# A change to a kernel

A Trainium2 kernel in raw Bass. Each change is traced through the code before it is run; then its result is given, and at the end why.

## The inputs

From the reference program:

~~~python
D_MODEL = 2048
BATCH = 1
SEQ = 256
DEPTH = 2
N_MIXERS = 4
EPS = 1e-6
SSM_D_INNER = 2 * D_MODEL
SSM_HEAD_DIM = 64
SSM_N_HEADS = SSM_D_INNER // SSM_HEAD_DIM
SSM_N_GROUPS = 8
SSM_HEADS_PER_GROUP = SSM_N_HEADS // SSM_N_GROUPS
SSM_D_STATE = 128
SSM_CONV = 4
SSM_CHUNK = 128
SSM_CONV_DIM = SSM_D_INNER + 2 * SSM_N_GROUPS * SSM_D_STATE
SSM_IN_DIM = SSM_D_INNER + SSM_CONV_DIM + SSM_N_HEADS
NSA_N_HEADS = 16
NSA_HEAD_DIM = D_MODEL // NSA_N_HEADS
NSA_KV_GROUPS = 4
NSA_HEADS_PER_GROUP = NSA_N_HEADS // NSA_KV_GROUPS
NSA_KV_DIM = NSA_KV_GROUPS * NSA_HEAD_DIM
NSA_CMP_STRIDE = 16
NSA_CMP_BLOCK = 2 * NSA_CMP_STRIDE
NSA_CMP_HIDDEN = 256
NSA_SEL_BLOCK = 64
NSA_TOP_N = 16
NSA_WINDOW = 512
NSA_Q_BLOCK = 32
NSA_IN_DIM = NSA_N_HEADS * NSA_HEAD_DIM + 6 * NSA_KV_DIM + 3 * NSA_N_HEADS
NSA_FORCE = 1e4
GDN_QK_HEADS = 16
GDN_V_HEADS = 32
GDN_HEAD_DIM = 128
GDN_KEY_DIM = GDN_QK_HEADS * GDN_HEAD_DIM
GDN_VAL_DIM = GDN_V_HEADS * GDN_HEAD_DIM
GDN_CONV = 4
~~~

The reference program's inputs, by name, type and shape:

~~~text
x: float32 [1, 256, 2048]
mix_norm: float32 [2, 2048]
ffn_norm: float32 [2, 2048]
ssm_w_in: float32 [1, 2048, 10304]
ssm_conv_w: float32 [1, 4, 6144]
ssm_conv_b: float32 [1, 6144]
ssm_dt_bias: float32 [1, 64]
ssm_a_log: float32 [1, 64]
ssm_d: float32 [1, 64]
ssm_norm: float32 [1, 4096]
ssm_w_out: float32 [1, 4096, 2048]
nsa_w_in: float32 [1, 2048, 5168]
nsa_q_norm: float32 [1, 128]
nsa_k_norm: float32 [1, 128]
nsa_cmp_pos: float32 [1, 32, 128]
nsa_cmp_k_w1: float32 [1, 4096, 256]
nsa_cmp_k_w2: float32 [1, 256, 128]
nsa_cmp_v_w1: float32 [1, 4096, 256]
nsa_cmp_v_w2: float32 [1, 256, 128]
nsa_w_out: float32 [1, 2048, 2048]
gdn_w_in: float32 [0, 2048, 12352]
gdn_conv_w: float32 [0, 4, 8192]
gdn_a_log: float32 [0, 32]
gdn_dt_bias: float32 [0, 32]
gdn_norm: float32 [0, 128]
gdn_w_out: float32 [0, 4096, 2048]
sgu_w_in: float32 [0, 2048, 8192]
sgu_norm: float32 [0, 4096]
sgu_w_s: float32 [0, 16, 128, 128]
sgu_b_s: float32 [0, 16, 128]
sgu_w_out: float32 [0, 4096, 2048]
ffn_w_gu: float32 [2, 2048, 11264]
ffn_conv_w: float32 [2, 3, 5632]
ffn_conv_b: float32 [2, 5632]
ffn_w_down: float32 [2, 5632, 2048]
~~~

## The kernel

This version passes the check below. Parts that the changes do not touch are left out, as marked.

~~~python
from contextlib import ExitStack
import numpy as np
import concourse.bass as bass
from concourse import mybir
P = 128
T = 256
L = 128
D_TILES = 2048 // P
RING = 4
UNIT = 8
EPS = 1e-6
GROUPS = 8
GH = 8
HD = 64
XT_G = 4
HEADS = GROUPS * GH
S_TILES = XT_G * GROUPS
FFN_TILES = 5632 // P
KVG = 4
HPG = 4
NCMP = T // 16 - 1
CMP_L = 32
CMP_N = 2 * KVG * NCMP
CMP_PAD = T - CMP_N
NEG = -1e30
# ... lines 26 to 32 left out
CONST = {}
_at = 0
for _name, _n in (("mix_norm", 2 * D_TILES), ("ffn_norm", 2 * D_TILES), ("ssm_conv_w", 6 * GROUPS * 4),
                  ("ssm_conv_b", 6 * GROUPS), ("ssm_d", S_TILES), ("ssm_norm", S_TILES),
                  ("ffn_conv_w", 2 * FFN_TILES * 3), ("ffn_conv_b", 2 * FFN_TILES), ("q_norm", 1),
                  ("k_norm", 1), ("pos", CMP_L)):
    CONST[_name] = _at
# ... lines 40 to 46 stand in the diff
        self.cuts = UNITS_OF[blocks]
        self.units = tiles * len(self.cuts)
# ... lines 49 to 69 stand in the diff
            return (on or ctx).enter_context(nc.sbuf_tensor(name, shape, dt))
        def sem(name):
            return ctx.enter_context(nc.semaphore(name))
        raw = sb("raw", [P, RING, UNIT * P])
        w_hi = sb("w_hi", [P, RING, UNIT * P], F32R)
        w_lo = sb("w_lo", [P, RING, UNIT * P], F32R)
        resid = sb("resid", [P, D_TILES, T])
        xn = sb("xn", [P, D_TILES, 2 * T], F32R)
        cst = sb("cst", [P, N_CONST])
        ones = sb("ones", [P, P])
# ... lines 80 to 88 left out
        with ExitStack() as st:
            y_ssm = sb("y_ssm", [P, S_TILES, 2 * T], F32R, st)
# ... lines 91 to 93 left out
            xdt = sb("xdt", [P, 2, XT_G * P], F32, st)
            xw = sb("xw", [P, XT_G * P], F32, st)
            sbt = sb("sbt", [P, 3 * L], F32, st)
            wcum = sb("wcum", [P, GH, 2, L], F32, st)
            cex = sb("cex", [P, GH, L], F32, st)
            yz = sb("yz", [P, XT_G, T], F32, st)
            grs = sb("grs", [P, T], F32, st)
            xpad = sb("xpad", [P, 3 + T], F32, st)
            cv = sb("cv", [P, T], F32, st)
# ... lines 103 to 108 stand in the diff
            gcv = sb("gcv", [P, T], F32, st)
            gact = sb("gact", [P, T], F32, st)
            up = sb("up", [P, T], F32, st)
        with ExitStack() as st:
            with ExitStack() as st2:
                cin = [sb(f"cin{i}", [P, CMP_L * CMP_N + CMP_PAD], F32R, st2) for i in range(2)]
            o_nsa = sb("o_nsa", [P, D_TILES, 2 * T], F32R, st)
            kv = sb("kv", [P, 24, T], F32, st)
            q = sb("q", [P, D_TILES, T], F32, st)
# ... lines 118 to 143 left out
            krc = sb("krc", [P, KVG * NCMP], F32, st)
            q_st, qsq = q[:, 0:HPG], q[:, HPG:2 * HPG]
            prs = [pr2[:, 0], pr2[:, 1], q[:, 13:16].rearrange("p a t -> p (a t)").rearrange("p (b n) -> p b n", b=2)]
# ... lines 147 to 155 stand in the diff
        unit_split = sem("unit_split")
        unit_used = sem("unit_used")
        cross_copied = sem("cross_copied")
        tile_out = sem("tile_out")
        x_landed = [sem(f"x_landed{c}") for c in range(4)]
        consts_landed = sem("consts_landed")
# ... lines 162 to 167 stand in the diff
        raw_sum = sem("raw_sum")
        out_stored = sem("out_stored")
        dt_abs, dt_exp, dt_step = sem("dt_abs"), sem("dt_exp"), sem("dt_step")
        a_exp, cum_ready, ncum_ready = sem("a_exp"), sem("cum_ready"), sem("ncum_ready")
        wend_ready, cum_stored, tk_formed, tk_ready = sem("wend_ready"), sem("cum_stored"), sem("tk_formed"), sem("tk_ready")
# ... lines 173 to 179 left out
        yn_ready, y_rounded, y_ready = sem("yn_ready"), sem("y_rounded"), sem("y_ready")
        gpad_set, gconv_begun, gtap, gate_act = sem("gpad_set"), sem("gconv_begun"), sem("gtap"), sem("gate_act")
        h_formed, hid_rounded, hid_ready = sem("h_formed"), sem("hid_rounded"), sem("hid_ready")
# ... lines 183 to 194 left out
        o_done, pt1_ready, o_rounded, o_ready = sem("o_done"), sem("pt1_ready"), sem("o_rounded"), sem("o_ready")
        def loop(eng, first, n, body):
            if n > first:
                body(first)
            if n - first == 2:
                body(first + 1)
            elif n - first > 2:
                with eng.Fori(first + 1, n) as i:
                    body(i)
# ... lines 204 to 213 left out
        def norm_weight(n, m):
            at = CONST["ffn_norm" if n % 2 else "mix_norm"] + n // 2 * D_TILES
            return cst[:, bass.ds(m + at, 1)]
        def is_body(i, n):
            return isinstance(i, int) and i == n
        def q_bodies(eng, body, attend):
            body(0)
            body(1)
            with eng.Fori(2, KVG) as g:
                body(g)
            for v in range(8):
                attend(KVG - 1, v)
        block = ctx.enter_context(nc.Block())
# ... lines 227 to 241 stand in the diff
                load(ph[name])
            p = ph["down1"]
            def store(m):
                sp.wait_ge(tile_out, p.tile0 + 1 + m)
                sp.dma_start(out[:, m], resid[:, m]).then_inc(out_stored, 16)
            loop(sp, 0, D_TILES, store)
            sp.wait_ge(out_stored, 16 * D_TILES)
        @block.scalar
        def _(act):
            for c in range(4):
                act.dma_start(resid[:, 4 * c:4 * c + 4], x_in[:, 4 * c:4 * c + 4]).then_inc(x_landed[c], 16)
            act.dma_start(cst[:], consts_in).then_inc(consts_landed, 16)
            act.dma_start(hc[:], head_in).then_inc(consts_landed, 16)
            def round_unit(c, n, i=0, step=0):
                if not n:
                    return
                w, slot = c + i * step, c % RING
                act.wait_ge(raw_landed[slot], (c // RING + 1) * 16 + i * (step * 16 // RING))
                if c >= RING:
                    act.wait_ge(unit_used, w - RING + 1)
# ... lines 262 to 269 stand in the diff
                act.wait_ge(ssum_done, n + 1)
                act.activation(rstd[:], ps[2][:, 0:T], ACT.Sqrt, scale=1.0 / (D_TILES * P), bias=eps[:, 0:1]).then_inc(std_ready, 1)
            def stream_norm(n, scratch):
                act.wait_ge(ssum_done, n + 1)
                act.activation(rstd[:], ps[2][:, 0:T], ACT.Sqrt, scale=1.0 / (D_TILES * P), bias=eps[:, 0:1]).then_inc(std_ready, 1)
                for k in range(4):
                    act.wait_ge(norm_y, 4 * n + k + 1)
                    act.activation(xn[:, 4 * k:4 * k + 4, 0:T], scratch[k % 2][:], ACT.Copy).then_inc(xn_rounded, 1)
            for w in range(RING):
                round_unit(w, unit_sizes[w])
            act.wait_ge(eps_set, 1)
            act.wait_ge(consts_landed, 32)
            stream_norm(0, norm_a)
            def dt_body(i, nxt):
                p = ph["dt"]
                round_unit(p.unit0 + RING, nxt[0])
                round_unit(p.unit0 + RING + 1, nxt[1])
                take_cross(p, 0, 0)
                act.activation(hc[:, 1:2], hc[:, 1:2], ACT.Exp).then_inc(a_exp, 1)
                act.wait_ge(tile_out, 1)
# ... lines 290 to 299 stand in the diff
                act.wait_ge(tile_out, p.tile0 + k + 1 + g * p.per_body)
                act.wait_ge(conv_act, n)
                act.activation(cv[:], xpad[:, 3:3 + T], ACT.Identity, scale=cst[:, bass.ds(n * 4 + (CONST["ssm_conv_w"] + 3), 1)],
                               bias=cst[:, bass.ds(n + CONST["ssm_conv_b"], 1)]).then_inc(conv_begun, 1)
# ... lines 304 to 312 left out
            def z_silu(g, t):
                act.wait_ge(tile_out, ph["ssm"].tile0 + 7 + t + g * ph["ssm"].per_body)
                act.activation(sz[:, t], sz[:, t], ACT.Silu).then_inc(z_act, 1)
            def scan_sbt(g):
                act.wait_ge(turned, g + 1)
                act.activation(sbt[:], ps[4][:, 0:3 * L], ACT.Copy).then_inc(sbt_ready, 1)
            def scan_ecum(g):
                act.wait_ge(cum_landed, 32 * (g + 1))
                act.activation(cex[:], cex[:], ACT.Exp).then_inc(ecum_ready, 1)
            DECAY_HEADS = (range(0, 2), range(2, 5), range(5, 8))
            def scan_decay(g, half):
                act.wait_ge(cum_masked, g + 1)
                for h in DECAY_HEADS[half]:
                    for c in range(2):
                        last = act.activation(wcum[:, h, c], wcum[:, h, c], ACT.Exp, bias=tk[:, 2 + c, bass.ds(g * GH + h, 1)])
                last.then_inc(decay_ready, 1)
# ... lines 329 to 334 left out
            def scan_std(g):
                act.wait_ge(gss_done, g + 1)
                act.activation(grs[:], ps[4][:, 0:T], ACT.Sqrt, scale=1.0 / (XT_G * P), bias=eps[:, 0:1]).then_inc(gstd_ready, 1)
            def scan_round(g):
                act.wait_ge(yn_ready, g + 1)
                act.activation(y_ssm[:, bass.ds(g * XT_G, XT_G), 0:T], yz[:], ACT.Copy).then_inc(y_rounded, 1)
            def ssm_body(g, nxt, scan=True):
                p = ph["ssm"]
                for v in range(p.body):
# ... lines 344 to 346 left out
                    round_unit(p.unit0 + RING + v, nxt[v], g, p.body)
                    if v % 2 and v == DECAY_ENDS and scan:
                        scan_decay(g - 1, 2)
                    if v % 2:
                        if 1 <= k <= 6:
                            conv_silu(g, k - 1)
                        take_cross(p, g, k)
                    elif k >= 7:
                        z_silu(g, k - 7)
                    if scan:
# ... lines 357 to 363 stand in the diff
            DECAY_ENDS = 5
            SCAN_ACT = ((1, scan_sbt), (3, scan_ecum), (3, lambda g: scan_decay(g, 0)), (4, lambda g: scan_decay(g, 1)),
                        (6, scan_state), (12, scan_square), (15, scan_std), (17, scan_round))
            p = ph["ssm"]
            ssm_body(0, (p.sizes * 3)[RING:], scan=False)
# ... lines 369 to 390 stand in the diff
            def ffn(l, p_gu, p_down):
                def body(j, nxt):
                    jj = j + l * FFN_TILES
                    for v in range(4):
                        round_unit(p_gu.unit0 + RING + v, nxt[v], j, 4)
                        if v == 0 and is_body(j, 0):
                            stream_std(1 + 2 * l)
                        if v == 1:
                            take_cross(p_gu, j, 0)
                        if v == 2:
                            act.wait_ge(tile_out, p_gu.tile0 + 1 + 2 * j)
                            act.wait_ge(gate_act, jj)
                            act.activation(gcv[:], gpad[:, 2:2 + T], ACT.Identity,
                                           scale=cst[:, bass.ds(j * 3 + (CONST["ffn_conv_w"] + 3 * l * FFN_TILES + 2), 1)],
                                           bias=cst[:, bass.ds(j + (CONST["ffn_conv_b"] + l * FFN_TILES), 1)]).then_inc(gconv_begun, 1)
# ... lines 406 to 415 left out
            out_tiles(ph["ssm_out"], 1)
# ... lines 417 to 485 left out
            def attend(G, v):
                if v == 0:
                    act.wait_ge(qss_done, G + 1)
                    act.wait_ge(exp_done, HPG * G)
                    act.activation(rq[:], ps[6][:, 0:2 * HPG].rearrange("p (c h) -> p c h", c=2), ACT.Sqrt,
                                   bias=eps[:, 1:2]).then_inc(qstd_ready, 1)
                if 1 <= v <= 4:
                    exps(G, v - 1)
                if 3 <= v <= 6:
                    pt0_copy(G, v - 3)
                if v >= 5:
                    o_round(G, v - 5)
                if v == 7:
                    o_round(G, 3)
            def q_body(g):
                p = ph["q"]
                for v in range(p.body):
# ... lines 503 to 507 left out
                    elif v == 1:
                        act.wait_ge(kcmp_done, 1)
                        act.activation(kcsq, ps[6][:, 0:KVG * NCMP], ACT.Square).then_inc(ksq_ready, 1)
                    elif v == 3:
                        act.wait_ge(kss_done, 2)
                        act.activation(krc[:], ps[6][:, P:P + KVG * NCMP], ACT.Sqrt, scale=1.0 / P,
                                       bias=eps[:, 0:1]).then_inc(kstd_ready, 1)
            q_bodies(act, q_body, attend)
            out_tiles(ph["nsa_out"], 3)
            ffn(1, ph["gu1"], ph["down1"])
# ... lines 518 to 529 stand in the diff
                    kb = k0 + b
                    hi, lo = w_hi[:, slot, b * P:(b + 1) * P], w_lo[:, slot, b * P:(b + 1) * P]
                    if kb:
                        pe.matmul(acc[:, n:2 * n], lo, x[:, kb, 0:n], start=False, stop=False)
                    mm = pe.matmul(acc[:, 0:2 * n], hi, x[:, kb, 0:2 * n], start=(kb == 0), stop=(kb == p.blocks - 1))
                    if kb == 0:
                        mm = pe.matmul(acc[:, n:2 * n], lo, x[:, kb, 0:n], start=False, stop=False)
                mm.then_inc(unit_used, 1)
            def cmp_unit(p, v):
                k, x, slot, acc = v // 4, cin[v // 8], (p.unit0 + v) % RING, bank(p, v // 4)
                if v % 4 == 0:
                    pe.wait_ge(tile_out, p.tile0 + k - 1)
                pe.wait_ge(unit_split, p.unit0 + v + 1)
                n = KVG * NCMP
                for b in range(UNIT):
                    kb = (v % 4) * UNIT + b
                    hi, lo = w_hi[:, slot, b * P:(b + 1) * P], w_lo[:, slot, b * P:(b + 1) * P]
                    xs = x[:, kb * CMP_N:kb * CMP_N + T]
                    wide = T if kb else T + n
                    if kb:
                        pe.matmul(acc[:, n:n + T], lo, xs, start=False, stop=False)
                    mm = pe.matmul(acc[:, 0:wide], hi, x[:, kb * CMP_N:kb * CMP_N + wide], start=(kb == 0), stop=(kb == p.blocks - 1))
                    if kb == 0:
# ... lines 553 to 559 stand in the diff
                    if v < 2:
                        pe.wait_ge(xn_ready, 2 * v + 2 if n == 0 else XN_READY[n] - D_TILES // 2 * (1 - v))
                    gemm_unit(p, 0, v, xn)
                    if v == 0 and n:
                        stream_norm(n)
            def gemm(p, x, first=0, n=T):
                def body(i):
                    for v in range(p.body):
# ... lines 568 to 574 stand in the diff
                pe.wait_ge(ncum_ready, 1)
                pe.wait_ge(wend_ready, 1)
                for a, src in enumerate((wcum[0:HEADS, 4, 0], wcum[0:HEADS, 4, 1], wcum[0:HEADS, 6, 0], wcum[0:HEADS, 6, 1],
                                         wcum[0:HEADS, 7, 0])):
                    mm = pe.transpose(ps[3][:, a * HEADS:(a + 1) * HEADS], src, ident[0:HEADS, 0:HEADS])
                mm.then_inc(tk_formed, 1)
            def scan_turn(g):
# ... lines 582 to 586 left out
                for c in range(2):
                    cut = slice(c * L, (c + 1) * L)
# ... lines 589 to 596 left out
            def scan_y(g):
# ... lines 598 to 600 left out
                for h in range(GH):
# ... lines 602 to 605 left out
                    mm = pe.matmul(y[:, L:T], xw[:, xh], cex[:, h], start=False, stop=True)
                mm.then_inc(y_done, 1)
            def scan_sumsq(g):
                pe.wait_ge(ysq_ready, g + 1)
                sq = xdt[:].rearrange("p c n -> p (c n)")
                for t in range(XT_G):
                    mm = pe.matmul(ps[4][:, 0:T], ones[:], sq[:, t * T:(t + 1) * T], start=(t == 0), stop=(t == XT_G - 1))
                mm.then_inc(gss_done, 1)
            p = ph["ssm"]
            SCAN_PE = ((0, scan_turn), (4, scan_state), (10, scan_y), (15, scan_sumsq))
            def ssm_body(g, scan=True):
                for v in range(p.body):
                    gemm_unit(p, g, v, xn)
                    if scan:
# ... lines 620 to 638 stand in the diff
            gemm(ph["kvs"], xn)
            for v in range(ph["cmp"].body):
                if v % 8 == 0:
                    pe.wait_ge(cin_ready, v // 8 + 1)
                cmp_unit(ph["cmp"], v)
                if 2 <= v <= 5:
                    g = v - 2
                    pe.wait_ge(tile_out, ph["kvs"].tile0 + 16)
                    for a in range(4):
                        tile = (12, 20)[a // 2] + g
                        mm = pe.transpose(ps[2 + g][:, a * P:(a + 1) * P], kv[:, tile, (a % 2) * L:(a % 2 + 1) * L], ident[:])
                    mm.then_inc(vt_done, 1)
                if v == 6:
                    pe.wait_ge(ksq_ready, 4)
                    for a in range(4 * KVG):
                        mm = pe.matmul(ps[6][:, a:a + 1], ksq[a // 4][:, (a % 4) * L:(a % 4 + 1) * L], ones[:, 0:1], start=True, stop=True)
                    mm.then_inc(kss_done, 1)
                if 11 <= v <= 14:
# ... lines 657 to 659 left out
                    pe.matmul(ps[2 + n][:], ones[:], kdiag[:, 4 * n:4 * n + 4], start=True, stop=True).then_inc(kbc_done, 1)
# ... lines 661 to 707 left out
            def outputs(G, h):
# ... lines 709 to 719 left out
                mm.then_inc(o_done, 1)
            def attend(G, v):
                if v == 0:
                    query_sums(G)
                if 3 <= v <= 6:
                    turn_probs(G, v - 3)
                if v < 4:
                    scores(G, v)
                if v >= 4:
                    outputs(G, v - 4)
            def q_body(g):
                if is_body(g, 1):
                    pe.wait_ge(k_ready, 5)
                for v in range(ph["q"].body):
                    gemm_unit(ph["q"], g, v, xn)
                    if not is_body(g, 0):
                        attend(g - 1, v)
                    elif v == 0:
                        compressed()
                    elif v == 2:
                        pe.wait_ge(ksq_ready, 5)
# ... lines 741 to 749 stand in the diff
            TT, TS, STT = dve.tensor_tensor, dve.tensor_scalar, dve.scalar_tensor_tensor
            def split_unit(c, n, i=0, step=0):
                if not n:
                    return
                w, slot = c + i * step, c % RING
                dve.wait_ge(unit_rounded, w + 1)
                TT(w_lo[:, slot, 0:n * P], raw[:, slot, 0:n * P], w_hi[:, slot, 0:n * P].bitcast(F32), ALU.subtract).then_inc(unit_split, 1)
            def tile_sum(p, i, k, dst, n=T):
                dve.wait_ge(cross_copied, p.tile0 + k + 1 + i * p.per_body)
                summed = TT(dst, bank(p, k)[:, 0:n], cross[:, (p.tile0 + k) % 2, 0:n], ALU.add)
                if p.tile0 in SCALED:
                    summed.then_inc(raw_sum, 1)
                    dve.wait_ge(raw_sum, SCALED[p.tile0] + k + 1 + i * p.per_body)
                    TT(dst, dst, rstd[:] if len(dst.shape) == 2 else rstd[:].unsqueeze(1), ALU.mult).then_inc(tile_out, 1)
                else:
                    summed.then_inc(tile_out, 1)
            def stream_rstd(n):
                dve.wait_ge(std_ready, n + 1)
                dve.reciprocal(rstd[:], rstd[:]).then_inc(rstd_ready, 1)
                dve.wait_ge(rstd_ready, n + 1)
            def stream_norm(n, scratch):
                dve.wait_ge(std_ready, n + 1)
                dve.reciprocal(rstd[:], rstd[:]).then_inc(rstd_ready, 1)
                dve.wait_ge(rstd_ready, n + 1)
                name = "ffn_norm" if n % 2 else "mix_norm"
                def rest(k):
                    dve.wait_ge(xn_rounded, 4 * n + k + 1)
                    TT(xn[:, 4 * k:4 * k + 4, T:2 * T], scratch[k % 2][:], xn[:, 4 * k:4 * k + 4, 0:T].bitcast(F32), ALU.subtract).then_inc(xn_ready, 1)
                for k in range(4):
                    if k >= 2:
                        dve.wait_ge(xn_ready, 4 * n + k - 1)
                    for c in range(4):
                        m = 4 * k + c
                        last = STT(scratch[k % 2][:, c], resid[:, m], col(name, n // 2 * D_TILES + m), rstd[:], ALU.mult, ALU.mult)
                    last.then_inc(norm_y, 1)
                    if k:
                        rest(k - 1)
                rest(3)
# ... lines 788 to 793 stand in the diff
            stream_norm(0, norm_a)
            def dt_body(i, nxt):
# ... lines 796 to 826 stand in the diff
                tile_sum(p, g, k, xpad[:, 3:3 + T])
            def conv_tap_of(g, k, j):
                n = 6 * g + k
# ... lines 830 to 833 left out
                STT(cv[:], xpad[:, j:j + T], cst[:, bass.ds(n * 4 + (CONST["ssm_conv_w"] + j), 1)], cv[:], ALU.mult, ALU.add).then_inc(conv_tap, 1)
            def per_head(a, g):
                return tk[:, a, bass.ds(g * GH, GH)].unsqueeze(2).broadcast_to([P, GH, HD])
            def scan_xdt(g):
# ... lines 838 to 840 left out
                for c in range(2):
                    last = TT(xdt[:, c].rearrange("p (h d) -> p h d", h=GH), ps[2 + c][:].rearrange("p (h d) -> p h d", h=GH), per_head(c, g), ALU.mult)
                last.then_inc(xdt_ready, 1)
                dve.wait_ge(xdt_ready, g + 1)
                TT(xw[:].rearrange("p (h d) -> p h d", h=GH), xdt[:, 0].rearrange("p (h d) -> p h d", h=GH), per_head(4, g), ALU.mult).then_inc(xw_ready, 1)
# ... lines 846 to 861 left out
            def scan_norm(g):
# ... lines 863 to 867 left out
                last.then_inc(yn_ready, 1)
            def scan_rest(g):
                dve.wait_ge(y_rounded, g + 1)
                TT(y_ssm[:, bass.ds(g * XT_G, XT_G), T:2 * T], yz[:], y_ssm[:, bass.ds(g * XT_G, XT_G), 0:T].bitcast(F32), ALU.subtract).then_inc(y_ready, 1)
            SCAN_DVE = ((1, scan_xdt), (5, scan_w), (11, scan_yz), (16, scan_norm), (18, scan_rest))
            p = ph["ssm"]
            def ssm_body(g, nxt, scan=True):
                for v in range(p.body):
                    k = v // 2
                    taps = v % 2 == 0 and 1 <= k <= 6
                    split_unit(p.unit0 + RING + v, nxt[v], g, p.body)
# ... lines 879 to 883 left out
                    if scan:
                        for at, stage in SCAN_DVE:
                            if at == v:
# ... lines 887 to 892 stand in the diff
                        tile_sum(p, g, k, sz[:, k - 6])
            dve.wait_ge(pad_set, 1)
            ssm_body(0, (p.sizes * 3)[RING:], scan=False)
# ... lines 896 to 924 stand in the diff
            RESID = {ph[a].tile0: D_TILES * n for n, a in enumerate(("ssm_out", "down0", "nsa_out", "down1"))}
            def ffn(l, p_gu, p_down):
                dve.memset(gpad[:, 0:2], 0.0).then_inc(gpad_set, 1)
                dve.wait_ge(gpad_set, l + 1)
                def body(j, nxt):
                    jj = j + l * FFN_TILES
                    for v in range(4):
                        split_unit(p_gu.unit0 + RING + v, nxt[v], j, 4)
                        if v == 0 and is_body(j, 0):
# ... lines 934 to 937 left out
                        if v == 2:
                            dve.wait_ge(gconv_begun, jj + 1)
                            for a in (1, 0):
                                STT(gcv[:], gpad[:, a:a + T], cst[:, bass.ds(j * 3 + (CONST["ffn_conv_w"] + 3 * l * FFN_TILES + a), 1)],
                                    gcv[:], ALU.mult, ALU.add).then_inc(gtap, 1)
                                if a:
                                    dve.wait_ge(gtap, jj * 2 + 1)
                        if v == 3:
                            dve.wait_ge(hid_ready, jj)
# ... lines 947 to 955 left out
            out_tiles(ph["ssm_out"], 1)
# ... lines 957 to 1059 left out
            def attend(G, v):
                if v == 0:
                    dve.wait_ge(qstd_ready, G + 1)
                    dve.reciprocal(rq[:], rq[:]).then_inc(rq_step, 1)
                if v < 4:
                    mask(G, v)
                if 3 <= v <= 6:
                    pt1_copy(G, v - 3)
                if 1 <= v <= 4:
                    normalise(G, v - 1)
                if v >= 5:
                    o_rest(G, v - 5)
                if v == 7:
                    o_rest(G, 3)
            def q_body(g):
                p = ph["q"]
                for v in range(p.body):
# ... lines 1077 to 1088 left out
                    elif v == 4:
                        dve.wait_ge(kstd_ready, 2)
                        dve.reciprocal(krc[:], krc[:]).then_inc(krs_ready, 1)
                        dve.wait_ge(krs_ready, 2)
                        STT(kcn[:], ps[6][:, 0:KVG * NCMP], kqn[:], krc[:], ALU.mult, ALU.mult).then_inc(k_ready, 1)
# ... lines 1094 to 1101 left out
            q_bodies(dve, q_body, attend)
            out_tiles(ph["nsa_out"], 3)
            ffn(1, ph["gu1"], ph["down1"])
        @block.gpsimd
        def _(pool):
            pool.memset(ones[:], 1.0).then_inc(ones_set, 1)
            pool.memset(ident[:], 0.0).then_inc(ident_zero, 1)
            pool.wait_ge(ident_zero, 1)
            pool.affine_select(out=ident[:], in_=ident[:], compare_op=ALU.not_equal, fill=1.0, base=0, pattern=[[-1, P]],
# ... lines 1111 to 1135 stand in the diff
            pool.wait_ge(tk_ready, 1)
            def scan(g):
                pool.wait_ge(y_done, g)
                pool.dma_start(wcum[:].rearrange("p h c l -> p h (c l)"), cum_dram[bass.ds(g * GH, GH), :].partition_broadcast(P)).then_inc(cum_landed, 16)
                pool.dma_start(cex[:], cum_dram[bass.ds(g * GH, GH), L:T].partition_broadcast(P)).then_inc(cum_landed, 16)
                pool.wait_ge(conv_act, g * 6 + 6)
                pool.wait_ge(y_ready, g)
                pool.wait_ge(cum_landed, g * 32 + 32)
                pool.tensor_tensor(yz[:], xf[:], cst[:, bass.ds(g * XT_G + CONST["ssm_d"], XT_G)].unsqueeze(2).broadcast_to([P, XT_G, T]),
                                   ALU.mult).then_inc(xd_ready, 1)
# ... lines 1146 to 1151 left out
                pool.tensor_tensor(cex[:], cex[:], bc[:, 1, L:T].unsqueeze(1).broadcast_to([P, GH, L]), ALU.mult).then_inc(cex_ready, 1)
# ... lines 1153 to 1167 left out
            def stage(G):
                pool.wait_ge(o_done, G * HPG)
                pool.tensor_copy(v_st, kvt[:, bass.ds(G, 1)].rearrange("p o a d -> p (o a d)"))
                pool.tensor_copy(vcs[:], vcn[:, bass.ds(G, 1)].rearrange("p o d -> p (o d)")).then_inc(staged, 1)
# ... lines 1172 to 1186 left out
def blocks_of(w, order=None):
# ... lines 1188 to 1245 left out
~~~

## The check

Each version is built for the chip and then run in the instruction-level simulator with its race detector on. The run must end, and the outputs must be finite and agree with the reference within bounds. A version can fail by a data race, a semaphore race, a deadlock, NaN or inf, wrong values, a read of memory that it has not written, or a refusal by the build. The simulator fills memory that was never written with NaN and refuses most reads of bytes that still belong to an earlier tile.

## Change 1, to the kernel above

~~~diff
--- before.py
+++ after.py
@@ -40,7 +40,7 @@
     _at += _n
 N_CONST = _at
 class Phase:
-    def __init__(self, before, blocks, tiles, dram, first_tile=0, per_body=2):
+    def __init__(self, before, blocks, tiles, dram, first_tile=0, per_body=2, banks=None, together=1):
         self.unit0 = before.unit0 + before.units if before else 0
         self.tile0 = before.tile0 + before.tiles if before else 0
         self.blocks, self.tiles, self.dram, self.first = blocks, tiles, dram, first_tile
@@ -49,21 +49,29 @@
         self.per_body = per_body
         self.body = per_body * len(self.cuts)
         self.n = tiles // per_body
+        self.banks = banks or [(self.tile0 + k) % 2 for k in range(per_body)]
+        self.bank_age = len(banks) if banks else 2
+        cuts = range(len(self.cuts))
+        self.order = [(k, c) for k in range(per_body) for c in cuts]
+        if together > 1:
+            self.order.sort(key=lambda u: (u[0] // together, u[1] == cuts[-1]))
+        self.ends = {v: k for v, (k, c) in enumerate(self.order) if c == cuts[-1]}
         assert self.n == 1 or (self.body % RING == 0 and per_body % 2 == 0)
-        self.sizes = [self.cuts[v % len(self.cuts)] for v in range(self.body)]
+        self.sizes = [self.cuts[c] for k, c in self.order]
 def trunk(nc, x_in, consts_in, head_in, w_ssm_in, w_ssm_out, w_gu0, w_gu1, w_down0, w_down1, w_nsa_in,
           w_cmp, w_cmp2, w_nsa_out, out):
     ph = {}
     last = None
-    for name, blocks, tiles, dram, first, per in (
-            ("dt", 16, 1, w_ssm_in, 0, 1), ("ssm", 16, 80, w_ssm_in, 1, 10), ("ssm_out", 32, 16, w_ssm_out, 0, 2),
+    for name, blocks, tiles, dram, first, per, *more in (
+            ("dt", 16, 1, w_ssm_in, 0, 1), ("ssm", 16, 80, w_ssm_in, 1, 10, [1, 5, 6, 7, 0]),
+            ("ssm_out", 32, 16, w_ssm_out, 0, 4, [1, 5, 6, 7], 4),
             ("gu0", 16, 88, w_gu0, 0, 2), ("down0", 44, 16, w_down0, 0, 2),
             ("gates", 16, 1, w_nsa_in, 0, 1), ("kvc", 16, 8, w_nsa_in, 1, 2), ("kvs", 16, 16, w_nsa_in, 9, 2),
-            ("cmp", 32, 4, w_cmp, 0, 4), ("q", 16, 16, w_nsa_in, 25, HPG), ("nsa_out", 16, 16, w_nsa_out, 0, 2),
+            ("cmp", 32, 4, w_cmp, 0, 4), ("q", 16, 16, w_nsa_in, 25, HPG), ("nsa_out", 16, 16, w_nsa_out, 0, 4, [0, 1, 2, 3], 2),
             ("gu1", 16, 88, w_gu1, 0, 2), ("down1", 44, 16, w_down1, 0, 2)):
-        last = ph[name] = Phase(last, blocks, tiles, dram, first, per)
+        last = ph[name] = Phase(last, blocks, tiles, dram, first, per, *more)
     order = list(ph)
-    unit_sizes = [n for name in order for n in ph[name].cuts * ph[name].tiles]
+    unit_sizes = [n for name in order for n in ph[name].sizes * ph[name].n]
     ctx = ExitStack()
     with ctx:
         def sb(name, shape, dt=F32, on=None):
@@ -103,6 +111,8 @@
             tk = sb("tk", [P, 5, HEADS], F32, st)
             hc = sb("hc", [HEADS, 2], F32, st)
             norm_a = [yz, sz]
+            heads4 = wcum[:].rearrange("p (a h) c l -> p a (h c l)", a=2)
+            xsq = [heads4[:, 0], heads4[:, 1], cex[:].rearrange("p h l -> p (h l)"), xdt[:].rearrange("p c n -> p (c n)")]
         with ExitStack() as st:
             hid = sb("hid", [P, FFN_TILES, 2 * T], F32R, st)
             gpad = sb("gpad", [P, 2 + T], F32, st)
@@ -147,9 +157,8 @@
             pts = [pt[:], q[:, 9:13].rearrange("p (b a) t -> p b (a t)", b=2)]
             v_st = kv[:, 6:8].rearrange("p a t -> p (a t)")
         ps = [ctx.enter_context(nc.psum_tensor(f"ps{i}", [P, 2 * T], F32)) for i in range(8)]
-        SSM_BANKS = (1, 5, 6, 7, 0)
         def bank(p, k):
-            return ps[SSM_BANKS[k % 5] if p is ph["ssm"] else (p.tile0 + k) % 2]
+            return ps[p.banks[k % len(p.banks)]]
         cum_dram = nc.dram_tensor("cum_scratch", (HEADS, T), F32, kind="Internal").ap()
         raw_landed = [sem(f"raw_landed{i}") for i in range(RING)]
         unit_rounded = sem("unit_rounded")
@@ -162,6 +171,7 @@
         ones_set, ident_set, eps_set = sem("ones_set"), sem("ident_set"), sem("eps_set")
         ident_zero = sem("ident_zero")
         resid_step = sem("resid_step")
+        xsq_ready = sem("xsq_ready")
         sq_formed, ssq_step = sem("sq_formed"), sem("ssq_step")
         ssum_done, std_ready, rstd_ready = sem("ssum_done"), sem("std_ready"), sem("rstd_ready")
         norm_y, xn_rounded, xn_ready = sem("norm_y"), sem("xn_rounded"), sem("xn_ready")
@@ -227,15 +237,15 @@
         @block.sync
         def _(sp):
             def load(p):
-                per_tile = len(p.cuts)
                 def body(i):
                     for v in range(p.body):
                         w = p.unit0 + v + i * p.body
                         slot = (p.unit0 + v) % RING
                         if not isinstance(w, int) or w >= RING:
                             sp.wait_ge(unit_split, w - RING + 1)
-                        m = i * p.per_body + (v // per_tile + p.first)
-                        c0, n = sum(p.cuts[:v % per_tile]), p.sizes[v]
+                        k, c = p.order[v]
+                        m = i * p.per_body + (k + p.first)
+                        c0, n = sum(p.cuts[:c]), p.sizes[v]
                         sp.dma_start(raw[:, slot, 0:n * P], p.dram[m, :, c0 * P:(c0 + n) * P]).then_inc(raw_landed[slot], 16)
                 loop(sp, 0, p.n, body)
             for name in order:
@@ -262,8 +272,9 @@
                 act.activation(w_hi[:, slot, 0:n * P], raw[:, slot, 0:n * P], ACT.Copy).then_inc(unit_rounded, 1)
             def take_cross(p, i, k, n=T):
                 t = p.tile0 + k + i * p.per_body
-                act.wait_ge(unit_used, p.unit0 + (k + 1) * len(p.cuts) + i * p.body)
-                if p is ph["ssm"]:
+                end = next(v for v in p.ends if p.ends[v] == k)
+                act.wait_ge(unit_used, p.unit0 + end + 1 + i * p.body)
+                if p.bank_age > 2:
                     act.wait_ge(tile_out, t - 1)
                 act.activation(cross[:, (p.tile0 + k) % 2, 0:n], bank(p, k)[:, n:2 * n], ACT.Copy).then_inc(cross_copied, 1)
             def stream_std(n):
@@ -290,10 +301,6 @@
                 act.activation(wcum[0:HEADS, 1], wcum[0:HEADS, 0], ACT.Abs).then_inc(dt_abs, 1)
                 act.wait_ge(dt_abs, 1)
                 act.activation(wcum[0:HEADS, 1], wcum[0:HEADS, 1], ACT.Exp, scale=-1.0).then_inc(dt_exp, 1)
-                act.wait_ge(cum_ready, 2)
-                act.activation(wcum[0:HEADS, 6], wcum[0:HEADS, 5], ACT.Copy, scale=-1.0).then_inc(ncum_ready, 1)
-                act.activation(wcum[0:HEADS, 7, 0], wcum[0:HEADS, 5, 0], ACT.Exp, scale=-1.0,
-                               bias=wcum[0:HEADS, 5, 0, L - 1:L]).then_inc(wend_ready, 1)
             bodies(act, ph["dt"], dt_body)
             def conv_first(p, g, k, c):
                 n = 6 * g + c
@@ -357,7 +364,12 @@
                         for at, stage in SCAN_ACT:
                             if at == v:
                                 stage(g - 1)
-                    elif v == 11:
+                    elif v == 10:
+                        act.wait_ge(cum_ready, 2)
+                        act.activation(wcum[0:HEADS, 6], wcum[0:HEADS, 5], ACT.Copy, scale=-1.0).then_inc(ncum_ready, 1)
+                        act.activation(wcum[0:HEADS, 7, 0], wcum[0:HEADS, 5, 0], ACT.Exp, scale=-1.0,
+                                       bias=wcum[0:HEADS, 5, 0, L - 1:L]).then_inc(wend_ready, 1)
+                    elif v == 14:
                         act.wait_ge(tk_formed, 1)
                         act.activation(tk[:], ps[3][:, 0:5 * HEADS].rearrange("p (a h) -> p a h", a=5), ACT.Copy).then_inc(tk_ready, 1)
                 z_silu(g, 3)
@@ -369,22 +381,26 @@
             loop(act, 1, p.n - 1, lambda g: ssm_body(g, (p.sizes * 3)[RING:]))
             end = p.unit0 + p.units - p.body + RING
             ssm_body(p.n - 1, unit_sizes[end:end + p.body])
-            for at, stage in SCAN_ACT:
-                if at == 6:
-                    scan_decay(GROUPS - 1, 2)
-                stage(GROUPS - 1)
+            def last_scan_step(v):
+                for at, stage in ((1, scan_sbt), (2, scan_ecum), (2, lambda g: scan_decay(g, 0)), (2, lambda g: scan_decay(g, 1)),
+                                  (2, lambda g: scan_decay(g, 2)), (3, scan_state), (7, scan_square), (10, scan_std), (11, scan_round)):
+                    if at == v:
+                        stage(GROUPS - 1)
             def weighted(n, m, p):
                 act.wait_ge(tile_out, p.tile0 + 1 + m)
                 act.activation(xn[:, bass.ds(m, 1), 0:T], resid[:, bass.ds(m, 1)], ACT.Copy, scale=norm_weight(n, m)).then_inc(xn_rounded, 1)
             def out_tiles(p, n):
-                per = len(p.cuts)
                 def body(i, nxt):
                     for v in range(p.body):
                         round_unit(p.unit0 + RING + v, nxt[v], i, p.body)
-                        if n < 4 and v % per == 0 and not (v == 0 and is_body(i, 0)):
-                            weighted(n, i * p.per_body + (v // per - 1), p)
-                        if v % per == per - 1:
-                            take_cross(p, i, v // per)
+                        if n < 4 and v == 0 and not is_body(i, 0):
+                            weighted(n, i * p.per_body - 1, p)
+                        if v in p.ends:
+                            if n < 4 and p.ends[v]:
+                                weighted(n, i * p.per_body + (p.ends[v] - 1), p)
+                            take_cross(p, i, p.ends[v])
+                        if p is ph["ssm_out"] and is_body(i, 0):
+                            last_scan_step(v)
                 bodies(act, p, body)
                 if n < 4:
                     weighted(n, D_TILES - 1, p)
@@ -518,12 +534,12 @@
         @block.tensor
         def _(pe):
             def gemm_unit(p, i, v, x, n=T):
-                per = len(p.cuts)
-                k0, slot = sum(p.cuts[:v % per]), (p.unit0 + v) % RING
-                k, t = v // per, p.tile0 + v // per
+                k, cut = p.order[v]
+                k0, slot = sum(p.cuts[:cut]), (p.unit0 + v) % RING
+                t = p.tile0 + k
                 acc = bank(p, k)
-                before = 5 if p is ph["ssm"] else 2
-                if v % per == 0 and (not isinstance(i, int) or t + i * p.per_body >= before):
+                before = p.bank_age
+                if cut == 0 and (not isinstance(i, int) or t + i * p.per_body >= before):
                     pe.wait_ge(tile_out, t - before + 1 + i * p.per_body)
                 pe.wait_ge(unit_split, p.unit0 + v + 1 + i * p.body)
                 for b in range(p.sizes[v]):
@@ -553,7 +569,7 @@
                         mm = pe.matmul(acc[:, n:n + T], lo, xs, start=False, stop=False)
                 mm.then_inc(unit_used, 1)
             def stream_norm(n):
-                pe.wait_ge(ssq_step, D_TILES * (n + 1))
+                pe.wait_ge(ssq_step, D_TILES * n)
                 pe.matmul(ps[2][:, 0:T], ones[:], ssq[:], start=True, stop=True).then_inc(ssum_done, 1)
             def gemm_first(n, p, x=None):
                 for v in range(p.body):
@@ -568,7 +584,11 @@
                         gemm_unit(p, i, v, x, n)
                 loop(pe, first, p.n, body)
             pe.wait_ge(ones_set, 1)
-            stream_norm(0)
+            for c in range(4):
+                pe.wait_ge(xsq_ready, c + 1)
+                for m in range(4):
+                    mm = pe.matmul(ps[2][:, 0:T], ones[:], xsq[c][:, m * T:(m + 1) * T], start=(c + m == 0), stop=(c + m == 6))
+            mm.then_inc(ssum_done, 1)
             gemm_first(0, ph["dt"])
             pe.wait_ge(ident_set, 1)
             def turn_dt():
@@ -620,19 +640,30 @@
                         for at, stage in SCAN_PE:
                             if at == v:
                                 stage(g - 1)
-                    elif v == 9:
+                    elif v == 12:
                         turn_dt()
             ssm_body(0, scan=False)
             loop(pe, 1, p.n, ssm_body)
-            for _, stage in SCAN_PE:
-                stage(GROUPS - 1)
-            pe.wait_ge(y_ready, GROUPS)
-            gemm(ph["ssm_out"], y_ssm)
+            p = ph["ssm_out"]
+            for v in range(p.body):
+                if v == 6:
+                    pe.wait_ge(y_ready, GROUPS - 1)
+                if v == 12:
+                    pe.wait_ge(y_ready, GROUPS)
+                gemm_unit(p, 0, v, y_ssm)
+                for at, stage in ((0, scan_turn), (3, scan_state), (6, scan_y), (9, scan_sumsq)):
+                    if at == v:
+                        stage(GROUPS - 1)
+            gemm(p, y_ssm, first=1)
             def ffn(l, p_gu, p_down):
                 gemm_first(1 + 2 * l, p_gu)
                 gemm(p_gu, xn, first=1)
-                pe.wait_ge(hid_ready, (l + 1) * FFN_TILES)
-                gemm(p_down, hid)
+                for v in range(p_down.body):
+                    k, c = p_down.order[v]
+                    if k == 0:
+                        pe.wait_ge(hid_ready, l * FFN_TILES + sum(p_down.cuts[:c + 1]))
+                    gemm_unit(p_down, 0, v, hid)
+                gemm(p_down, hid, first=1)
             ffn(0, ph["gu0"], ph["down0"])
             gemm_first(2, ph["gates"])
             gemm(ph["kvc"], xn)
@@ -741,9 +772,16 @@
                         pe.matmul(ps[6][:, P:P + KVG * NCMP], ones[:], kcsq, start=True, stop=True).then_inc(kss_done, 1)
                     elif v == 3:
                         turn_gates()
-            q_bodies(pe, q_body, attend)
+            def last_attend(G, v):
+                attend(G, v)
+                if v in (4, 6):
+                    pe.wait_ge(o_ready, UNIT)
+                    gemm_unit(ph["nsa_out"], 0, v // 2 - 2, o_nsa)
+            q_bodies(pe, q_body, last_attend)
             pe.wait_ge(o_ready, D_TILES)
-            gemm(ph["nsa_out"], o_nsa)
+            for v in (2, 3):
+                gemm_unit(ph["nsa_out"], 0, v, o_nsa)
+            gemm(ph["nsa_out"], o_nsa, first=1)
             ffn(1, ph["gu1"], ph["down1"])
         @block.vector
         def _(dve):
@@ -788,6 +826,10 @@
             dve.memset(eps[:, 0:1], EPS)
             dve.memset(eps[:, 1:2], EPS * P).then_inc(eps_set, 1)
             dve.memset(xpad[:, 0:3], 0.0).then_inc(pad_set, 1)
+            for c in range(4):
+                x = resid[:, 4 * c:4 * c + 4].rearrange("p a t -> p (a t)")
+                dve.wait_ge(x_landed[c], 16)
+                TT(xsq[c], x, x, ALU.mult).then_inc(xsq_ready, 1)
             for w in range(RING):
                 split_unit(w, unit_sizes[w])
             dve.wait_ge(consts_landed, 32)
@@ -796,31 +838,37 @@
                 p = ph["dt"]
                 split_unit(p.unit0 + RING, nxt[0])
                 split_unit(p.unit0 + RING + 1, nxt[1])
-                step = [0]
-                def link(ins):
-                    step[0] += 1
-                    ins.then_inc(dt_step, 1)
-                    dve.wait_ge(dt_step, step[0])
-                h = [wcum[0:HEADS, k].rearrange("p c l -> p (c l)") for k in range(GH)]
                 dve.wait_ge(cross_copied, 1)
                 STT(h[0], ps[0][0:HEADS, 0:T], hc[:, 0:1], cross[0:HEADS, 0], ALU.add, ALU.add).then_inc(tile_out, 1)
                 dve.wait_ge(tile_out, 1)
                 TS(h[4], h[0], 0.0, None, ALU.max)
-                dve.wait_ge(dt_exp, 1)
-                link(TS(h[2], h[1], 2.0, None, ALU.add))
-                link(dve.reciprocal(h[2], h[2]))
-                link(TT(h[2], h[2], h[1], ALU.mult))
-                link(TT(h[3], h[2], h[2], ALU.mult))
-                link(TS(h[1], h[3], 1.0 / 19, None, ALU.mult))
-                for k in range(8, 0, -1):
-                    link(STT(h[1], h[1], 1.0 / (2 * k + 1), h[3], ALU.add, ALU.mult))
-                link(STT(h[1], h[1], 1.0, h[2], ALU.add, ALU.mult))
-                link(STT(h[4], h[1], 2.0, h[4], ALU.mult, ALU.add))
-                dve.wait_ge(a_exp, 1)
-                link(TS(h[6], h[4], hc[:, 1:2], -1.0, ALU.mult, ALU.mult))
-                for c in range(2):
-                    dve.tensor_tensor_scan(wcum[0:HEADS, 5, c], ones[0:HEADS, 0:L], wcum[0:HEADS, 6, c], 0.0,
-                                           ALU.mult, ALU.add).then_inc(cum_ready, 1)
+            step = [0]
+            h = [wcum[0:HEADS, k].rearrange("p c l -> p (c l)") for k in range(GH)]
+            def link(ins):
+                step[0] += 1
+                ins.then_inc(dt_step, 1)
+                dve.wait_ge(dt_step, step[0])
+            def dt_part(v):
+                if v == 0:
+                    dve.wait_ge(dt_exp, 1)
+                    link(TS(h[2], h[1], 2.0, None, ALU.add))
+                    link(dve.reciprocal(h[2], h[2]))
+                if v == 1:
+                    link(TT(h[2], h[2], h[1], ALU.mult))
+                    link(TT(h[3], h[2], h[2], ALU.mult))
+                    link(TS(h[1], h[3], 1.0 / 19, None, ALU.mult))
+                if 2 <= v <= 5:
+                    for k in (12 - 2 * v, 11 - 2 * v):
+                        link(STT(h[1], h[1], 1.0 / (2 * k + 1), h[3], ALU.add, ALU.mult))
+                if v == 6:
+                    link(STT(h[1], h[1], 1.0, h[2], ALU.add, ALU.mult))
+                    link(STT(h[4], h[1], 2.0, h[4], ALU.mult, ALU.add))
+                if v == 7:
+                    dve.wait_ge(a_exp, 1)
+                    link(TS(h[6], h[4], hc[:, 1:2], -1.0, ALU.mult, ALU.mult))
+                    for c in range(2):
+                        dve.tensor_tensor_scan(wcum[0:HEADS, 5, c], ones[0:HEADS, 0:L], wcum[0:HEADS, 6, c], 0.0,
+                                               ALU.mult, ALU.add).then_inc(cum_ready, 1)
             bodies(dve, ph["dt"], dt_body)
             def conv_pad(p, g, k):
                 dve.wait_ge(conv_tap, 3 * (6 * g + k))
@@ -887,6 +935,8 @@
                                 stage(g - 1)
                     if taps:
                         conv_tap_of(g, k - 1, 0)
+                    if not scan:
+                        dt_part(v)
                     if v % 2 and k >= 6:
                         if k == 6 and scan:
                             dve.wait_ge(yz_step, 2 * g)
@@ -896,29 +946,34 @@
             loop(dve, 1, p.n - 1, lambda g: ssm_body(g, (p.sizes * 3)[RING:]))
             end = p.unit0 + p.units - p.body + RING
             ssm_body(p.n - 1, unit_sizes[end:end + p.body])
-            for _, stage in SCAN_DVE:
-                stage(GROUPS - 1)
+            def last_scan_step(v):
+                for at, stage in ((1, scan_xdt), (3, scan_w), (7, scan_yz), (10, scan_norm), (11, scan_rest)):
+                    if at == v:
+                        stage(GROUPS - 1)
             def weighted_rest(n, m):
                 flat = lambda a: a.rearrange("p o t -> p (o t)")
                 dve.wait_ge(xn_rounded, XN_READY[n] - D_TILES + 1 + m)
                 STT(flat(xn[:, bass.ds(m, 1), T:2 * T]), flat(resid[:, bass.ds(m, 1)]), norm_weight(n, m),
                     flat(xn[:, bass.ds(m, 1), 0:T]).bitcast(F32), ALU.mult, ALU.subtract).then_inc(xn_ready, 1)
             def out_tiles(p, n):
-                per = len(p.cuts)
                 def body(i, nxt):
                     for v in range(p.body):
                         split_unit(p.unit0 + RING + v, nxt[v], i, p.body)
-                        if n < 4 and v % per == 1 and not (v == 1 and is_body(i, 0)):
-                            weighted_rest(n, i * p.per_body + (v // per - 1))
-                        if v % per == per - 1:
-                            k = v // per
+                        if n < 4 and v == 1 and not is_body(i, 0):
+                            weighted_rest(n, i * p.per_body - 1)
+                        if p is ph["ssm_out"] and is_body(i, 0):
+                            last_scan_step(v)
+                        if v in p.ends:
+                            k = p.ends[v]
                             t = (p.tile0 + k) % 2
+                            if n < 4 and k:
+                                weighted_rest(n, i * p.per_body + (k - 1))
                             m = i * p.per_body + k
                             row = resid[:, bass.ds(m, 1)].rearrange("p o t -> p (o t)")
                             dve.wait_ge(cross_copied, p.tile0 + k + 1 + i * p.per_body)
                             TT(row, row, cross[:, t], ALU.add).then_inc(resid_step, 1)
                             dve.wait_ge(resid_step, RESID[p.tile0] + k + 1 + i * p.per_body)
-                            TT(row, ps[t][:, 0:T], row, ALU.add).then_inc(tile_out, 1)
+                            TT(row, bank(p, k)[:, 0:T], row, ALU.add).then_inc(tile_out, 1)
                 bodies(dve, p, body)
                 if n < 4:
                     weighted_rest(n, D_TILES - 1)
@@ -1111,25 +1166,17 @@
                                channel_multiplier=1).then_inc(ident_set, 1)
             def stream_squares(n, p):
                 def ready(m):
-                    if p is None:
-                        pool.wait_ge(x_landed[m // 4], 16)
-                    else:
-                        pool.wait_ge(tile_out, p.tile0 + 1 + m)
+                    pool.wait_ge(tile_out, p.tile0 + 1 + m)
                 def add(m):
                     ready(m)
                     row = resid[:, bass.ds(m, 1)].rearrange("p o t -> p (o t)")
-                    pool.wait_ge(ssq_step, D_TILES * n + m)
+                    pool.wait_ge(ssq_step, D_TILES * (n - 1) + m)
                     pool.tensor_tensor(psq[:], row, row, ALU.mult).then_inc(sq_formed, 1)
-                    pool.wait_ge(sq_formed, (D_TILES - 1) * n + m)
+                    pool.wait_ge(sq_formed, (D_TILES - 1) * (n - 1) + m)
                     pool.tensor_tensor(ssq[:], ssq[:], psq[:], ALU.add).then_inc(ssq_step, 1)
                 ready(0)
                 pool.tensor_tensor(ssq[:], resid[:, 0], resid[:, 0], ALU.mult).then_inc(ssq_step, 1)
-                if p is None:
-                    for m in range(1, D_TILES):
-                        add(m)
-                else:
-                    loop(pool, 1, D_TILES, add)
-            stream_squares(0, None)
+                loop(pool, 1, D_TILES, add)
             pool.wait_ge(cum_ready, 2)
             pool.dma_start(cum_dram, wcum[0:HEADS, 5].rearrange("p c l -> p (c l)")).then_inc(cum_stored, 16)
             pool.wait_ge(cum_stored, 16)
~~~

### Trace

1. Hunks in order.
 - `Phase`: gains `banks`, `bank_age`, `order`, `ends`; `sizes` follows `order`.
 - Phase table: `ssm_out` becomes 4 tiles per body on banks 1,5,6,7, together 4; `nsa_out` becomes 4 per body on banks 0..3, together 2.
 - `xsq`: four [P,1024] views over `wcum`, `cex`, `xdt`; new semaphore `xsq_ready`.
 - `bank`, `load`, `take_cross`, `gemm_unit`: use the new tables.
 - ScalarE: `ncum_ready`/`wend_ready` work moves to the first ssm body at v=10, the `tk` copy to v=14; the last scan moves into `ssm_out`.
 - TensorE: first norm sums come from `xsq`; `turn_dt` at v=12; last scan inside `ssm_out`; down projections wait on `hid_ready` per cut; `last_attend` starts `nsa_out`.
 - VectorE: forms `xsq`; `dt_part` is spread over v=0..7; last scan and residual sums move.
 - GpSimd: the first `stream_squares` goes, counts shift by one norm.

2. `xsq`. Does each view hold 4 tiles of 256? `wcum` is 8*2*128 = 2048 columns, halved to 1024; `cex` 8*128 = 1024; `xdt` 2*512 = 1024. VectorE writes each after `x_landed[c]`, TensorE reads after `xsq_ready` c+1. `start` holds only at c=m=0, `stop` only at c=m=3, so `ps[2]` gets one group of 16. The first overwrite, `STT(h[0]...)`, waits `cross_copied` 1, behind the dt gemm, which TensorE issues after these matmuls; the Trainium skill's TensorE page has matmuls complete in program order. `norm_a` is `yz`, `sz`, disjoint. Closed.

3. Removed norm 0 on GpSimd. `stream_norm(1)` waits `ssq_step` 16; `add(m)` waits 16*0+m and `sq_formed` m. Norm 2: 16+m and 15+m. The counts agree. The `x_landed` waits now stand on VectorE, the engine that reads `resid` in norm 0.

4. dt chain. v=2..5 give k = 8,7 / 6,5 / 4,3 / 2,1, the old eight links. `cum_ready` 2 comes at VectorE v=7; ScalarE waits at v=10; TensorE `turn_dt` at v=12 follows; the `tk` copy at v=14 waits `tk_formed`. Could TensorE `scan_turn(0)` overwrite `ps[3]` before that copy? At g=1, v=0 `gemm_unit` waits for unit 20 of the phase, rounded by ScalarE at v=16, after v=14 on a strict FIFO engine. GpSimd's first `wcum`/`cex` load waits `tk_ready`, past every dt reader. No cycle either: ScalarE's v=10 rounding needs only TensorE unit 10.

5. `ssm_out`, tile0 = 81. Blocks 32 in cuts of 8 (the `UNITS_OF` line is left out; `cmp_unit` uses four units of UNIT for 32 blocks) give 16 units: v=0..11 cuts 0..2 of tiles 0..3, v=12..15 the last cuts; ends {12:0, 13:1, 14:2, 15:3}. Banks: tile 81 on bank 1 waits `tile_out` 78, and the last ssm user is tile 76. Tile 82 on bank 5 waits 79, last user 77. Tiles 83 and 84 wait 80 and 81, last users 78 and 79. Each open group has its own bank, so no `first_mm` clears another's bits.

6. Data for it. Cuts 0..2 read groups 0..5. Group 5's `scan_rest` is at g=6, v=18 on VectorE, ahead of the split at v=19 which TensorE needs in g=7. The last cut reads groups 6 and 7, at v=12 behind `y_ready` 8. Does that wait hang? `scan_rest(7)` is at VectorE v=11, whose split needs TensorE unit 11, already issued. The stages run turn 0, sbt/xdt 1, decay 2, state 3, y 6, yz/square 7, sumsq 9, std/norm 10, round/rest 11, each behind a finished unit of the same v. Internal waits of some stages are left out.

7. `cross` slots in age-4 phases: `take_cross` waits `tile_out` t-1, so tile t-2, the previous user of the slot, is summed. `weighted` for tile m comes at the next end, or at v=0 of the next body; `weighted_rest` matches at v=1. Body 0: ScalarE v=13 waits `tile_out` 82, given by VectorE at v=12. No circular wait.

8. Down projection. For k=0, cut c waits `hid_ready` for the sum of cuts through c, exactly the blocks it reads; later tiles follow all 44. Closed.

9. `nsa_out`. tile0: 1+80+16+88+16+1+8+16+4+16 = 246. Blocks 16 give two cuts (`dt_body` and ffn's four units for two tiles confirm it), so `body` = 4*2 = 8, `n` = 4. Order with together 2: (0,0),(1,0),(0,1),(1,1),(2,0),(3,0),(2,1),(3,1); ends {2:0, 3:1, 6:2, 7:3}. Tile 246 on bank 0 waits only `tile_out` 243; last q user is tile 244. The attention of G=3 consumes group 3's queries, so its operands come from those tiles' sums; the inner waits of `query_sums` are left out.

10. Which units of body 0 does TensorE run? In `last_attend`, `gemm_unit(ph["nsa_out"], 0, v // 2 - 2, o_nsa)` at v=4 and 6 gives units 0 and 1. Then `for v in (2, 3)` gives units 2 and 3. Then `gemm(ph["nsa_out"], o_nsa, first=1)` runs `loop(pe, 1, 4, ...)`, i=1..3. Units 4..7 of body 0 (tiles 2 and 3) are issued nowhere on TensorE.

11. Do the others skip them too? Sync loads `range(p.body)` = 8 units; ScalarE and VectorE run all 8 v in `out_tiles`. Let U = `unit0`. After unit 3, `unit_used` = U+4. TensorE's next unit is i=1, v=0: it waits `tile_out` 250-4+1 = 247, then `unit_split` U+9. Split of unit U+8 is VectorE body 0, v=4, waiting `unit_rounded` U+9. That rounding is ScalarE body 0, v=4: `act.wait_ge(unit_used, w - RING + 1)` with w = U+8 needs U+5. The fifth increment can come only from TensorE's blocked unit. Nothing else increments `unit_used`.

12. Could some wait be met by surplus? All earlier phases issue each unit once: `ssm_out` 16 then first=1, down 0 likewise. `unit_used` therefore stands at exactly U+4. The cycle TensorE → VectorE → ScalarE → TensorE is closed on every schedule.

13. The bank, ring and scan moves before `nsa_out` close on the printed lines. The certain fault is the missing four units of the first `nsa_out` body, where the forecast is that TensorE, ScalarE and VectorE stop for ever before any output tile is stored.

Verdict before the run: it deadlocks (chance of passing: 3 in 100).

### Result

The version deadlocked.

~~~text
DeadlockException: Deadlock detected!
simulate(): machine quiescent with 48 timeline(s) still parked — deadlock:
  core 0 I-12427: parked on SemWait { wait: SyncWait { sync_type: semaphore, id: 104, ant_name: Some("unit_rounded"), wait_mode: sem_ge_imm, wait_value: Some(605), wait_reg: None }, receive_overhead_ns: 7 }
  core 0 I-13225: parked on SemWait { wait: SyncWait { sync_type: semaphore, id: 108, ant_name: Some("tile_out"), wait_mode: sem_ge_reg, wait_value: None, wait_reg: Some("Pool_tmp_13221") }, receive_overhead_ns: 8 }
  core 0 I-13336: parked on SemWait { wait: SyncWait { sync_type: semaphore, id: 105, ant_name: Some("unit_split"), wait_mode: sem_ge_reg, wait_value: None, wait_reg: Some("SP_tmp_948") }, receive_overhead_ns: 0 }
  core 0 I-3517: parked on SemWait { wait: SyncWait { sync_type: semaphore, id: 106, ant_name: Some("unit_used"), wait_mode: sem_ge_imm, wait_value: Some(601), wait_reg: None }, receive_overhead_ns: 8 }
[cut]
~~~

## Trying a fix

Steps 9 to 11 found it: U is 596, so `unit_rounded` 605 is U+9, awaited in I-12427, and `unit_used` 601 is U+5, awaited in I-3517. The cut list agrees. TensorE must issue units 2 to 7; the other printed hand-written first bodies cover `body`.

~~~diff
--- before.py
+++ after.py
@@ -780,5 +780,5 @@
             q_bodies(pe, q_body, last_attend)
             pe.wait_ge(o_ready, D_TILES)
-            for v in (2, 3):
+            for v in range(2, ph["nsa_out"].body):
                 gemm_unit(ph["nsa_out"], 0, v, o_nsa)
             gemm(ph["nsa_out"], o_nsa, first=1)
~~~

All eight units of body 0 are now issued, so `unit_used` passes 601 and body 1 finds its counts. Units 4 and 5 open banks 2 and 3, which the attention used, but only after `o_ready` 16; their `tile_out` waits, 245 and 246, are met. The remaining risk is a fault in `nsa_out` or the second ffn, which the deadlock hid; `down1` repeats the form of `down0`, so that risk is modest. Chance of passing: 88 in 100.

The patched version passed the check.

The run confirms the cause: with units 2 to 7 issued the check passes, though the patched version was not run on a chip. The patch cures the fault, and units 0 and 1 stay inside `last_attend`.

`UNITS_OF` is left out, so U = 596 rests on inferred cut counts that fit the message; the gap of four between 605 and 601 does not depend on U. The printed part of the message does not show TensorE's own wait. That "the attention used" banks 2 and 3 also rests on left-out lines.

## Why change 1 failed

The rule comes from the code: each unit that sync, ScalarE and VectorE process needs its own increment of `unit_used` from TensorE, because the rounding of the unit `RING` places later and the copy in `take_cross` wait for that count. Before the change `gemm(ph["nsa_out"], o_nsa)` ran from body 0, so TensorE covered `range(p.body)` like the other queues. A chip would hang too (not run): the Trainium skill's page on debugging hangs lists unsatisfiable semaphore waits among the usual causes.

The trace in hindsight. The verdict before the run was right. Steps 10 to 12 decided it: the missing units, the closed cycle and the exact count.

One statement went too far: step 13 says the earlier moves "close on the printed lines", while step 6 itself records "Internal waits of some stages are left out". Step 9, on `nsa_out` itself, rests on the left-out waits of `query_sums` and says so. Those points were open when written. The patched version keeps these moves and changes only the unit range; its pass settles them for the check, not for the chip.

To carry over. When a phase's first body is issued by hand so that other work can be interleaved, count the hand-issued units against `body` on every queue, above all when the same change doubles the tiles per body, before trusting the `first=1` loop that follows.
